# A change to a kernel

A Trainium2 kernel in raw Bass. Each change is traced through the code before it is run; then its result is given, and at the end why.

## The inputs

From the reference program:

~~~python
D_MODEL = 2048
BATCH = 1
SEQ = 256
DEPTH = 2
MLSTM_WIDTH = D_MODEL
MLSTM_HEADS = 4
MLSTM_HEAD_DIM = MLSTM_WIDTH // MLSTM_HEADS
CHUNK = 128
QK_CONV = 5
FGATE_BIAS_LO = 3.0
FGATE_BIAS_HI = 6.0
CONV_WIDTH = D_MODEL
CONV_KERNEL = 31
EPS = 1e-6
_SIZES = (MLSTM_WIDTH,) * 5 + (4 * MLSTM_HEADS,) + (CONV_WIDTH,) * 3 + (D_MODEL,) * 2
N_IN = int(sum(_SIZES))
_OFFSETS = tuple(int(o) for o in np.cumsum(_SIZES)[:-1])
GATE_OFFSET = 5 * MLSTM_WIDTH
kernel_name = "bidir_mlstm_conformer_conv_gated_hybrid"
_drawn_inputs = setup_inputs
def setup_inputs(seed: int = 0) -> dict:
    key = jax.random.key(seed)
    ks = jax.random.split(key, 16)
    f32 = jnp.float32
    L, D, H = DEPTH, D_MODEL, MLSTM_HEADS
    nrm = lambda k, shape, scale: scale * jax.random.normal(k, shape, f32)
    x = nrm(ks[0], (BATCH, SEQ, D), 1.0)
    norm_w = 1.0 + nrm(ks[1], (L, D), 0.02)
    w_in = nrm(ks[2], (L, D, N_IN), D ** -0.5)
    b_in = nrm(ks[3], (L, N_IN), 0.02)
    f_bias = jnp.linspace(FGATE_BIAS_LO, FGATE_BIAS_HI, H, dtype=f32)
    b_in = b_in.at[:, GATE_OFFSET + H:GATE_OFFSET + 2 * H].add(f_bias)
    b_in = b_in.at[:, GATE_OFFSET + 3 * H:GATE_OFFSET + 4 * H].add(f_bias)
    qk_conv_w = nrm(ks[4], (L, QK_CONV, 2 * MLSTM_WIDTH), QK_CONV ** -0.5)
    mlstm_norm_w = 1.0 + nrm(ks[5], (L, MLSTM_WIDTH), 0.02)
    w_a = nrm(ks[6], (L, MLSTM_WIDTH, D), MLSTM_WIDTH ** -0.5)
    dw_w = nrm(ks[7], (L, CONV_KERNEL, CONV_WIDTH), CONV_KERNEL ** -0.5)
    dw_b = nrm(ks[8], (L, CONV_WIDTH), 0.02)
    ln_w = 1.0 + nrm(ks[9], (L, CONV_WIDTH), 0.02)
    ln_b = nrm(ks[10], (L, CONV_WIDTH), 0.02)
    w_b = nrm(ks[11], (L, CONV_WIDTH, D), CONV_WIDTH ** -0.5)
    w_out = nrm(ks[12], (L, D, D), D ** -0.5)
    final_norm_w = 1.0 + nrm(ks[13], (D,), 0.02)
    return {"x": x, "norm_w": norm_w, "w_in": w_in, "b_in": b_in,
            "qk_conv_w": qk_conv_w, "mlstm_norm_w": mlstm_norm_w, "w_a": w_a,
            "dw_w": dw_w, "dw_b": dw_b, "ln_w": ln_w, "ln_b": ln_b, "w_b": w_b,
            "w_out": w_out, "final_norm_w": final_norm_w}
def setup_inputs(seed=0):
    import zlib
    import numpy as np
    out = dict(_drawn_inputs(seed))
    spreads = {}
    factors = {'norm_w': 3.038,
     'mlstm_norm_w': 6.278,
     'dw_b': 5.337,
     'ln_w': 8.0,
     'ln_b': 8.0,
     'final_norm_w': 2.778}
    for name, (base, spread) in spreads.items():
        noise = np.random.default_rng([zlib.crc32(name.encode()), seed]).standard_normal(out[name].shape)
        drawn = base * np.exp(spread * noise) if base else spread * noise
        out[name] = __import__('jax').numpy.asarray(drawn.astype(out[name].dtype))
    for name, factor in factors.items():
        out[name] = (out[name] * factor).astype(out[name].dtype)
    return out
~~~

## The kernel

This version passes the check below. Parts that the changes do not touch are left out, as marked.

~~~python
from contextlib import ExitStack
import concourse.bass as bass
from concourse import mybir
# ... lines 4 to 9 stand in the diff
L = 2
D = 2048
S = 256
ST = S // P
KT = D // P
H = 4
HT = KT // H
# ... lines 17 to 19 left out
PAD = DW_TAPS // 2
CW = S + PAD
SKEW = 112
EPS = 1e-6
NG = 4 * H
GATE0 = 5 * D
GLU_A, GLU_B, Z_B, G_A, G_B = (GATE0 + NG + i * D for i in range(5))
# ... lines 27 to 29 left out
ROW_STEP = 32
MROWS = LOW_AT + 2 * H
QC = 4
KQ = KT // QC
PC = 2 * P
N_GLU, N_HEAD, N_GA, N_ZB, N_GB, N_OUT = KT, 10 * H, KT, KT // 2, KT, KT // 2
# ... lines 36 to 40 left out
AT_OUT = AT_GB + N_GB
NP = AT_OUT + N_OUT
# ... lines 43 to 51 left out
Y_PARTS = ((slice(0, D // 4), slice(D // 4, D // 2), slice(D // 2, D)),
           (slice(D // 2, 3 * D // 4), slice(3 * D // 4, D), slice(0, D // 2)))
class Steps:
    def __init__(self, eng, sem):
        self.eng, self.sem, self.base, self.k, self.outer = eng, sem, 0, 0, []
    def mark(self, instruction):
        instruction.then_inc(self.sem, 1)
        self.k += 1
    def wait(self, back=0):
        self.eng.wait_ge(self.sem, self.base + (self.k - back))
# ... lines 62 to 68 left out
def build_trunk(nc, x, norm_w, w_in, b_in, qk_conv_w, mlstm_norm_w, w_a, dw_w, dw_b,
                ln_w, ln_b, w_b, w_out, final_norm_w, out):
    with ExitStack() as ctx:
        def sb(name, shape, dt=F32):
            return ctx.enter_context(nc.sbuf_tensor(name, shape, dt))
        def sem(name):
            return ctx.enter_context(nc.semaphore(name))
        X = sb("X", [P, KT, S])
        Hs = sb("Hs", [P, KT, 2 * S], F32R)
        YC = sb("YC", [P, KT, 2 * S], F32R)
        sb("SKEW", [P, SKEW])
# ... lines 80 to 86 stand in the diff
        QPAD = sb("QPAD", [P, 2, S + QK_TAPS - 1])
        T = sb("T", [P, 2, 2, S])
        TOP = sb("TOP", [2 * H, S])
        ACC = sb("ACC", [P, 2, S])
        CWT = sb("CWT", [P, 2, DW_TAPS + 1])
        RR = sb("RR", [P, S])
        PAR = sb("PAR", [P, L * PARS + KT])
        IDENT = sb("IDENT", [P, P])
        ONES = sb("ONES", [P, P])
        GBIAS = sb("GBIAS", [2 * NG, L])
        SEL = sb("SEL", [2 * NG, NG])
        PICK = sb("PICK", [2 * NG, 4, 2 * H])
        CCOL = sb("CCOL", [P, ST, 2 * H])
# ... lines 100 to 105 stand in the diff
        NW = sb("NW", [P, KT])
        GS = sb("GS", [P, KT, 2, NG], F32R)
        WH, WL = W[:, :, 0, :, :], W[:, :, 1, :, :]
        K_, V_, SO_ = (HEAD[:, HT * i:HT * (i + 1), :] for i in (0, 2, 3))
# ... lines 110 to 115 stand in the diff
        STACK = M[:, 2 * HT + 3, :]
        C_R, CB_R, EN_R, ENB_R = (STACK[ROW_STEP * i:ROW_STEP * i + 2 * H, :] for i in range(4))
        MR = GS[:, :, :, :].rearrange("p k a g -> p (k a g)")
        XROWS = M[:, :, :].rearrange("p (s a) b -> p s (a b)", s=ST)
        XQ = D // QC
        SQUARES = tuple(b[:].rearrange("p a b -> p (a b)") for b in (EW, QB))
        PROWS = CP[:, 0:(L * PBLK + 1) * P].rearrange("p (b c) -> p b c", c=P)
        ps = ctx.enter_context(nc.psum_tensor("ps", [P, 4, 2 * S], F32))
        px = ctx.enter_context(nc.psum_tensor("px", [P, 4, 2 * S], F32))
# ... lines 125 to 156 left out
        qk_summed, qk_silu = sem("qk_summed"), sem("qk_silu")
        mask_made, hsel_made, hcur_made = sem("mask_made"), sem("hsel_made"), sem("hcur_made")
        mr_clear, mr_made = sem("mr_clear"), sem("mr_made")
        stack_clear = sem("stack_clear")
        scores, m_spread, e_spread = sem("scores"), sem("m_spread"), sem("e_spread")
        e_ready, exp_made, masked = sem("e_ready"), sem("exp_made"), sem("masked")
# ... lines 163 to 169 stand in the diff
        ht_sq, ht_summed, ht_rms = sem("ht_sq"), sem("ht_summed"), sem("ht_rms")
        ht_added, ht_inv, ht_spread = sem("ht_added"), sem("ht_inv"), sem("ht_spread")
        z_silu, ya_made = sem("z_silu"), sem("ya_made")
        ya_hi, ya_lo = sem("ya_hi"), sem("ya_lo")
        ga_sig, gb_sig = sem("ga_sig"), sem("gb_sig")
        conv_made, mean_mm, centred = sem("conv_made"), sem("mean_mm"), sem("centred")
        c_sq, c_added = sem("c_sq"), sem("c_added")
        c_summed, ln_std = sem("c_summed"), sem("ln_std")
# ... lines 178 to 183 left out
        y_rows = [sem(f"y_rows{s}") for s in range(ST)]
# ... lines 185 to 187 left out
        w_in_v = w_in.rearrange("l (k p) n -> l p k n", p=P)
# ... lines 189 to 191 left out
        def param_rows(row, src):
            n, done = src.shape[1], 0
            while done < n:
                at = row + done
                k = min(n - done, P - at % P)
                row_loads.append((PROWS[at % P:at % P + k, ds(at // P, L, PBLK), :],
# ... lines 198 to 223 left out
        def _(sp):
            norm_rows, norm_src = row_loads[0]
            sp.dma_start(norm_rows, norm_src).then_inc(nw_in, 16)
            def load_x(q):
                cols = slice(q * XQ, (q + 1) * XQ)
# ... lines 229 to 235 left out
            def load_first(p):
                load_quarter(w_in_v, 0, (GLU_A, GLU_B)[p % 2], p // QC, p % QC, p // 2)
            def load_pair(w, l, col, n):
                for c in range(QC):
                    load_quarter(w, l, col, n, c)
# ... lines 241 to 246 left out
            sp.wait_ge(x_summed, ST)
            sp.dma_start(GW, w_in_v[0, :, :, GATE0:GATE0 + NG]).then_inc(gate_in, 16)
            for dst, src in row_loads[1:]:
                sp.dma_start(dst, src).then_inc(rows_in, 16)
            sp.wait_ge(gbias_clear, 1)
# ... lines 252 to 259 stand in the diff
                    load_pair(w_in_v, l, GLU_B, l * NP + 1)
                for j in range(1, N_GLU // 2):
                    n = l * NP + AT_GLU + j * 2
                    load_pair(w_in_v, l, j * PC + GLU_A, n)
                    load_pair(w_in_v, l, j * PC + GLU_B, n + 1)
                for h in range(0, H):
                    n = l * NP + AT_HEAD + h * 10
                    sp.wait_ge(v_made, l * H + h + 1)
                    sp.dma_start(VB, b_in[l:l + 1, h * DH + V_T * P:h * DH + V_T * P + DH].partition_broadcast(P)
                                 ).then_inc(v_bias_in, 16)
                    for i, first in enumerate((K_T, Q_T, V_T, O_T, Z_T)):
                        load_pair(w_in_v, l, h * DH + first * P, n + 2 * i)
                        load_pair(w_in_v, l, h * DH + (first * P + PC), n + (2 * i + 1))
                for j in range(0, N_GA // 2):
                    n = l * NP + AT_GA + j * 2
                    load_pair(w_in_v, l, j * PC + G_A, n)
                    load_pair(w_a_v, l, j * PC, n + 1)
                for j in range(0, N_ZB):
                    load_pair(w_in_v, l, j * PC + Z_B, l * NP + AT_ZB + j)
                for j in range(0, N_GB // 2):
                    n = l * NP + AT_GB + j * 2
                    load_pair(w_in_v, l, j * PC + G_B, n)
                    load_pair(w_b_v, l, j * PC, n + 1)
                for j in range(0, N_OUT):
                    load_pair(w_out_v, l, j * PC, l * NP + AT_OUT + j)
            for i in range(3):
                for s in range(ST):
# ... lines 287 to 289 left out
            sp.wait_ge(stored, 3 * 16 * ST)
        @block.gpsimd
        def _(pool):
            steps = Steps(pool, pool_steps)
            steps.mark(nc.gpsimd.memset(IDENT[:], 0.0))
            steps.wait()
# ... lines 296 to 304 left out
            steps.wait()
            pool.sem_inc(pads_made, 1)
            for d in range(2):
                steps.mark(nc.gpsimd.memset(MASK[:, d:d + 1], float(d)))
                steps.wait()
                steps.mark(nc.gpsimd.memset(MASK[0:H, d:d + 1], float(1 - d)))
            steps.wait()
            pool.sem_inc(mask_made, 1)
            for l in range(L):
# ... lines 314 to 316 left out
                with pool.Fori(0, H) as h:
# ... lines 318 to 327 left out
                    pool.wait_ge(pairs_out, l * NP + h * 10 + (AT_HEAD + 8))
                    nc.gpsimd.tensor_tensor(out=VS, in0=VS,
                                            in1=VB.unsqueeze(1).to_broadcast([P, ST, DH]),
                                            op=ALU.add).then_inc(v_made, 1)
        @block.scalar
        def _(act):
            def split_hi(n, c):
                act.wait_ge(raw_in[c], n * 16 + 16)
                act.wait_ge(multiplied, n * QC + (c + 1))
                nc.scalar.copy(WH[:, c, :, :], RAW[:, c, :, :]).then_inc(hi_made, 1)
# ... lines 338 to 349 left out
            def split_rest(n, k, first=1, last=QC):
                for c in range(first, last):
                    split_hi(n + (k + 1), c)
# ... lines 353 to 372 left out
            def square_rows(i):
                for q in range(2 * i, 2 * i + 2):
                    act.wait_ge(x_rows_in[q], 16)
                if i > 0:
                    act.wait_ge(x_summed, i * ST)
                cols = slice(i * D // 2, (i + 1) * D // 2)
                for s in range(ST):
                    at = i * ST + s
                    nc.scalar.activation(SQUARES[s], XROWS[:, s, cols], ACT.Square,
                                         accum_out=R4[:, at:at + 1]).then_inc(x_summed, 1)
            act.sem_inc(cb_lo, 1)
            act.sem_inc(v_made, 1)
# ... lines 385 to 419 left out
            for l in range(L):
# ... lines 421 to 427 left out
                def gates_high():
# ... lines 429 to 431 left out
                    nc.scalar.copy(GS[:, :, 0, :], GW).then_inc(gw_hi, 1)
                def gates_low_half():
                    act.wait_ge(gates_mm, l + 1)
                    nc.scalar.copy(GLOW, px[0:2 * NG, 0, S:2 * S]).then_inc(gates_low, 1)
# ... lines 436 to 442 left out
                if l == 0:
# ... lines 444 to 447 left out
                    nc.scalar.copy(T[:, 0, :, :], ps[:, 0:2, S:2 * S]).then_inc(low_out, 1)
# ... lines 449 to 486 left out
                nc.scalar.activation(A_R, px[0:2 * H, 2, S:2 * S], ACT.Abs)
                nc.scalar.copy(I_R, px[0:2 * H, 2, 0:S]).then_inc(f_abs, 1)
# ... lines 489 to 492 left out
                split_rest(n0, 3)
# ... lines 494 to 498 left out
                with act.Fori(2, N_GLU // 2) as j:
                    n = act.snap(l * NP + j * 2)
# ... lines 501 to 503 left out
                split_hi(l * NP + (AT_HEAD + 1), 0)
                with act.Fori(0, H) as h:
                    n = act.snap(l * NP + AT_HEAD + h * 10)
                    u = act.snap(l * H + h)
                    def bias(first):
                        return lambda t: par(l, h * HT + (B_MAIN + first + t))
                    split_rest(n, 0)
                    low_half(n, 0, bias(K_T))
                    for i, first in enumerate((K_T + 2, Q_T, Q_T + 2, None)):
                        split_rest(n, i + 1, 0, 1)
                        if i == 0:
                            act.wait_ge(e_ready, u + 1)
# ... lines 516 to 530 stand in the diff
                    act.wait_ge(ht_made, u + 1)
                    nc.scalar.activation(EW[:], KV_, ACT.Square).then_inc(ht_sq, 1)
                    split_rest(n, 8, 2)
                    low_half(n, 8, bias(Z_T))
                    split_rest(n, 9, 0, 1)
                    act.wait_ge(ht_summed, u + 1)
                    nc.scalar.activation(R4[:, 0:ST], px[:, 0:ST, 0], ACT.Sqrt, bias=EPSC[:],
                                         scale=1.0 / DH).then_inc(ht_rms, 1)
                    split_rest(n, 9, 1, 2)
                    for i in range(2):
                        if i == 1:
                            split_rest(n, 9, 2)
# ... lines 543 to 545 left out
                        nc.scalar.activation(z, z, ACT.Silu).then_inc(z_silu, 1)
                    split_hi(n + 11, 0)
                    act.wait_ge(ya_made, u + 1)
                    nc.scalar.copy(YC[:, ds(h * HT, HT), 0:S], KV_).then_inc(ya_hi, 1)
                with act.Fori(0, N_GA // 2) as j:
                    n = act.snap(l * NP + AT_GA + j * 2)
                    split_rest(n, 0)
# ... lines 553 to 556 left out
                n = l * NP + AT_ZB
                def zb_bias(j):
                    return lambda t: par(l, B_CONV + 2 * KT + 2 * j + t)
                def silu_zb(j):
                    act.wait_ge(pairs_out, n + (j + 3))
                    z = HEAD[:, 2 * j:2 * j + 2, :]
                    nc.scalar.activation(z, z, ACT.Silu).then_inc(zb_silu, 1)
                def square_c(g):
                    if g >= 2:
                        act.wait_ge(c_added, l * 4 + (g - 1))
# ... lines 567 to 576 left out
                def cb_high(g):
                    act.wait_ge(cb_made, l * 4 + (g + 1))
                    nc.scalar.copy(YC[:, 4 * g:4 * g + 4, 0:S], buf(g)[:]).then_inc(cb_hi, 1)
# ... lines 580 to 592 left out
                act.wait_ge(c_summed, l + 1)
# ... lines 594 to 633 left out
                nc.scalar.copy(Hs[:, 12:16, 0:S], M[:, 12:16, :]).then_inc(m_hi, 1)
# ... lines 635 to 660 left out
            for i in range(2):
                act.wait_ge(y_turned, 2 * i + 2)
                for cols in Y_PARTS[1][2 * i:2 * i + 2 - i]:
                    nc.scalar.activation(XROWS[:, 1, cols], ps[:].rearrange("p a b -> p (a b)")[:, cols],
                                         ACT.Identity, scale=R4[:, 1:2]).then_inc(y_rows[1], 1)
        @block.vector
        def _(dve):
            steps = Steps(dve, dve_steps)
            v = nc.vector
            def split_lo(n, c):
                dve.wait_ge(hi_made, n * QC + (c + 1))
                v.tensor_tensor(WL[:, c, :, :], RAW[:, c, :, :], WH[:, c, :, :].bitcast(F32),
                                ALU.subtract).then_inc(lo_made, 1)
# ... lines 674 to 682 left out
            v.memset(ONES[:], 1.0).then_inc(ones_made, 1)
# ... lines 684 to 691 left out
            steps.wait()
            dve.sem_inc(nw_made, 1)
            def weighed_low(at, d):
                dve.wait_ge(xw_hi, at * N_OUT + (d + 1))
# ... lines 696 to 698 left out
            def copy_duo(d):
# ... lines 700 to 702 left out
                v.tensor_copy(X[:, 2 * d:2 * d + 2, :], x_bank(d)).then_inc(x_copied, 1)
# ... lines 704 to 711 left out
            for at in (LOW_AT, LOW_AT + H):
                steps.wait()
# ... lines 714 to 718 left out
            steps.wait()
# ... lines 720 to 745 left out
            dve.wait_ge(x_summed, 2 * ST)
            v.tensor_tensor(R4[:, 0:ST], R4[:, 0:ST], R4[:, ST:2 * ST], ALU.add).then_inc(x_total, 1)
# ... lines 748 to 750 left out
            v.reciprocal(R4[:, 0:ST], R4[:, 0:ST]).then_inc(inv_made, 1)
# ... lines 752 to 758 left out
            for l in range(L):
# ... lines 760 to 780 left out
                def conv_begin(tile):
                    steps.wait()
# ... lines 783 to 787 left out
                def conv_taps(tile, first, last):
                    for i in range(first, last):
                        k = taps[i]
                        for t in range(2):
                            steps.wait(1)
                            src, w = conv_in(tile + t, k), CWT[:, t, k:k + 1]
                            if i == 0:
                                steps.mark(v.tensor_scalar(ACC[:, t, :], src, w,
                                                           CWT[:, t, DW_TAPS:DW_TAPS + 1],
                                                           ALU.mult, ALU.add))
                            else:
                                dst = src if k == PAD else ACC[:, t, :]
                                steps.mark(v.scalar_tensor_tensor(
                                    out=dst, in0=src, scalar=w, in1=ACC[:, t, :],
                                    op0=ALU.mult, op1=ALU.add))
                def glu_mul(tile, unit):
                    dve.wait_ge(glu_sig, unit)
                    dst = CP[:, ds(tile * CW, 2 * CW)].rearrange("p (t c) -> p t c", c=CW)
# ... lines 806 to 812 left out
                def make_gates():
                    dve.wait_ge(gates_low, l + 1)
                    steps.mark(v.tensor_tensor(GATES, px[0:2 * NG, 0, 0:S], GLOW, ALU.add))
                    steps.wait()
                    steps.mark(v.tensor_tensor(GATES, GATES, RR[0:2 * NG, :], ALU.mult))
                    steps.wait()
# ... lines 819 to 821 left out
                def glu_unbiased(j, unit):
                    dve.wait_ge(glu_sig, unit)
                    steps.wait()
# ... lines 825 to 830 left out
                if l == 0:
                    dve.wait_ge(inv_spread, 1)
                    steps.mark(v.tensor_copy(RR[:], px[:, 1, 0:S]))
                    steps.wait()
# ... lines 835 to 858 left out
                    steps.wait()
                    scaled_out(2, QB[:, 0:2, :])
                else:
# ... lines 862 to 864 left out
                    steps.wait()
# ... lines 866 to 888 left out
                    steps.wait()
# ... lines 890 to 894 left out
                steps.wait()
                dve.wait_ge(f_log, l + 1)
                steps.mark(v.tensor_tensor(F_R, F_R, A_R, ALU.subtract))
                steps.wait()
                steps.mark(v.tensor_tensor_scan(G_R, F_R, Z_R, 0.0, ALU.add, ALU.add))
                steps.wait()
                dve.wait_ge(stack_clear, l + 1)
                steps.mark(v.tensor_tensor(C_R, I_R, G_R, ALU.subtract))
                steps.wait()
                steps.mark(v.tensor_tensor_scan(TOP[:], C_R, C_R, 0.0, ALU.max, ALU.max))
                steps.mark(v.tensor_copy(CB_R, C_R[:, ::-1]))
                steps.wait(1)
                steps.mark(v.scalar_tensor_tensor(out=N_R, in0=G_R, scalar=-1.0, in1=TOP[:],
                                                  op0=ALU.mult, op1=ALU.subtract))
                steps.wait()
                steps.mark(v.tensor_scalar(EN_R, N_R, EXP_CAP, None, ALU.min))
                steps.wait()
# ... lines 912 to 919 left out
                with dve.Fori(0, 2) as i:
                    steps.enter(i, 3 + 4 + 2 * DW_TAPS)
                    n = dve.snap(l * NP + 4 + i * 6)
                    duo = dve.snap(i * 2)
# ... lines 924 to 941 left out
                for d in range(2):
                    at = d * (ROW_STEP + H)
# ... lines 944 to 952 left out
                steps.wait()
# ... lines 954 to 963 left out
                for h in range(H):
                    n = l * NP + AT_HEAD + h * 10
                    u = l * H + h
                    duo = h * 2 + 4
                    def with_taps(k, a, b, first=0):
                        cut = [a + (b - a) * max(c - first, 0) // (3 - first) for c in range(4)]
                        for c in range(first, QC):
                            split_lo(n + (k + 1), c)
                            if c < 3:
                                conv_taps(duo, cut[c], cut[c + 1])
                    def narrow_conv(i, dst, first):
                        dve.wait_ge(pairs_out, n + (i + 3))
                        for tap in range(QK_TAPS):
                            for t in range(2):
                                src = QPAD[:, t, tap:tap + S]
                                w = par(l, h * HT + (QK_W + tap * 2 * KT + first + t))
                                if tap == 0:
                                    steps.mark(v.tensor_scalar(dst[:, t, :], src, w, None, ALU.mult))
                                    continue
                                steps.wait(1)
                                ins = v.scalar_tensor_tensor(out=dst[:, t, :], in0=src, scalar=w,
                                                             in1=dst[:, t, :], op0=ALU.mult,
                                                             op1=ALU.add)
                                if tap == QK_TAPS - 1 and t == 1:
# ... lines 988 to 993 stand in the diff
                    dve.wait_ge(m_spread, u + 1)
                    for d in range(2):
                        for st in range(ST):
                            i = v.tensor_scalar(EW[:, 2 * d + st, :], px[:, 1, d * S:(d + 1) * S],
                                                CCOL[:, st, ds(h + d * H, 1)], 0.0,
                                                ALU.subtract, ALU.max)
# ... lines 1000 to 1017 stand in the diff
                    sc = px[:, 0, :].rearrange("p (a b) -> p a b", a=ST)
                    for d in range(2):
                        dve.wait_ge(masked, u * 2 + (d + 1))
                        i = v.scalar_tensor_tensor(out=QB[:, 2 * d:2 * d + 2, :], in0=sc,
                                                   scalar=float(DH) ** -0.5,
                                                   in1=EW[:, 2 * d:2 * d + 2, :],
# ... lines 1024 to 1026 left out
                    v.tensor_tensor(EW[:, 0:2, :], QB[:, 0:4:2, :], QB[:, 1:4:2, :], ALU.add
                                    ).then_inc(pw_summed, 1)
                    conv_taps(duo, 9, 11)
                    split_lo(n + 6, 1)
                    conv_taps(duo, 11, 13)
                    split_lo(n + 6, 2)
                    conv_taps(duo, 13, 15)
                    split_lo(n + 6, 3)
# ... lines 1035 to 1047 stand in the diff
                    conv_taps(duo, 15, 18)
                    split_lo(n + 7, 2)
                    conv_taps(duo, 18, 20)
                    split_lo(n + 7, 3)
# ... lines 1052 to 1054 left out
                    for d in range(2):
                        q = QB[:, 2 * d:2 * d + 2, :]
                        steps.mark(v.tensor_tensor(q, q, spread(px[:, 0, d * S:(d + 1) * S], 2),
                                                   ALU.mult))
# ... lines 1059 to 1065 stand in the diff
                    dve.wait_ge(o_sig, u * 2 + 2)
                    v.tensor_tensor(KV_, px[:, 2:4, :].rearrange("p a (b c) -> p (a b) c", c=S), SO_,
                                    ALU.mult).then_inc(ht_made, 1)
                    split_lo(n + 9, 1)
                    conv_taps(duo, 24, 26)
                    dve.wait_ge(ht_sq, u + 1)
                    steps.mark(v.tensor_tensor(EW[:, 0:2, :], EW[:, 0:2, :], EW[:, 2:4, :], ALU.add))
                    steps.wait()
                    v.tensor_tensor(EW[:, 0, :], EW[:, 0, :], EW[:, 1, :], ALU.add
                                    ).then_inc(ht_added, 1)
                    split_lo(n + 9, 2)
                    conv_taps(duo, 26, 29)
# ... lines 1078 to 1080 left out
                    v.reciprocal(R4[:, 0:ST], R4[:, 0:ST]).then_inc(ht_inv, 1)
                    one_head(h + 1)
                    split_lo(n + 10, 0)
                    conv_taps(duo, 29, DW_TAPS)
                    split_lo(n + 10, 1)
                    dve.wait_ge(ht_spread, u + 1)
                    steps.mark(v.tensor_tensor(KV_, KV_, spread(px[:, 0, S:2 * S], HT), ALU.mult))
# ... lines 1088 to 1090 left out
                    steps.wait()
                    for t in range(HT):
# ... lines 1093 to 1103 left out
                with dve.Fori(0, 2) as i:
                    steps.enter(i, 4 + 4 + 2 * DW_TAPS)
                    n = dve.snap(l * NP + AT_GA + i * 8)
                    duo = dve.snap(i * 2 + 12)
                    conv_begin(duo)
                    for j in range(4):
                        for k, dst in ((2 * j, QB[:, 0:2, :]), (2 * j + 1, QB[:, 2:4, :])):
# ... lines 1111 to 1113 left out
                            conv_taps(duo, 4 * k, 4 * k + 2)
                            split_lo(n + (k + 1), 2)
                            conv_taps(duo, 4 * k + 2, min(4 * k + 4, DW_TAPS))
                            split_lo(n + (k + 1), 3)
                            pair_out(n, k, dst)
# ... lines 1119 to 1124 left out
                n = l * NP + AT_ZB
# ... lines 1126 to 1133 left out
                def low_c(g):
                    dve.wait_ge(cb_hi, l * 4 + (g + 1))
                    v.tensor_tensor(YC[:, 4 * g:4 * g + 4, S:2 * S], buf(g)[:],
                                    YC[:, 4 * g:4 * g + 4, 0:S].bitcast(F32), ALU.subtract
                                    ).then_inc(cb_lo, 1)
                for g in range(1, 4):
                    steps.wait()
# ... lines 1141 to 1148 stand in the diff
                split_lo(n + 2, 0)
                dve.wait_ge(mean_mm, l + 1)
                steps.mark(v.tensor_scalar(RR[:], px[:, 0, 0:S], 1.0 / D, None, ALU.mult))
                steps.wait()
                for g in range(4):
                    v.tensor_tensor(conv_out(4 * g, 4), conv_out(4 * g, 4), spread(RR[:], 4),
                                    ALU.subtract).then_inc(centred, 1)
                    if g < 2:
                        split_lo(n + 2, g + 1)
                def add_c(g):
                    dve.wait_ge(c_sq, l * 4 + (g + 1))
                    if g > 1:
                        dve.wait_ge(c_added, l * 4 + (g - 1))
                    v.tensor_tensor(EW[:], EW[:], QB[:], ALU.add).then_inc(c_added, 1)
                add_c(1)
                split_lo(n + 2, 3)
                pair_out(n, 1, HEAD[:, 2:4, :])
                add_c(2)
# ... lines 1167 to 1174 stand in the diff
                split_lo(n + 4, 0)
                dve.wait_ge(ln_std, l + 1)
                steps.mark(v.reciprocal(RR[:], RR[:]))
                split_lo(n + 4, 1)
                steps.wait()
# ... lines 1180 to 1201 left out
                def add_b(tile, unit, n, k):
# ... lines 1203 to 1206 left out
                    steps.wait()
                    m = M[:, ds(tile, 2), :]
                    v.tensor_tensor(m, m, QB[:, 2:4, :], ALU.add).then_inc(m_sum, 1)
# ... lines 1210 to 1239 left out
                steps.wait()
# ... lines 1241 to 1249 left out
                for d in range(N_OUT):
# ... lines 1251 to 1258 left out
                    if last:
# ... lines 1260 to 1262 left out
                        for t in range(2):
# ... lines 1264 to 1270 left out
                            v.tensor_tensor(xt, xt, ps[:, 2 + t, S:2 * S], ALU.add).then_inc(tile_low, 1)
                            dve.wait_ge(tile_low, t + 1)
                            v.tensor_tensor(xt, xt, ps[:, 2 + t, 0:S], ALU.add).then_inc(tile_out, 1)
# ... lines 1274 to 1280 left out
            v.reciprocal(R4[:, 0:ST], R4[:, 0:ST]).then_inc(inv_made, 1)
            dve.wait_ge(inv_made, 2)
            for i in range(2):
                dve.wait_ge(y_turned, 2 * i + 1)
                for cols in Y_PARTS[0][2 * i:2 * i + 2 - i]:
                    v.tensor_scalar(XROWS[:, 0, cols], px[:].rearrange("p a b -> p (a b)")[:, cols],
                                    R4[:, 0:1], None, ALU.mult).then_inc(y_rows[0], 1)
        @block.tensor
        def _(pe):
            mm = nc.tensor.matmul
# ... lines 1291 to 1337 left out
            def turn_x(q):
# ... lines 1339 to 1344 left out
                for t in range(q * KQ, (q + 1) * KQ):
                    for s in range(ST):
                        at = (t % 2) * S + s * P
# ... lines 1348 to 1360 left out
            def sum_channels(bank, tiles, done):
                for t, tile in enumerate(tiles):
                    i = mm(px[:, bank, 0:S], ONES[:], tile, start=(t == 0),
                           stop=(t == len(tiles) - 1))
                i.then_inc(done, 1)
# ... lines 1366 to 1377 left out
            for l in range(L):
# ... lines 1379 to 1425 left out
                def sort_gates():
# ... lines 1427 to 1429 left out
                    for kind in range(2):
                        dst = px[0:2 * H, 2, kind * S:(kind + 1) * S]
                        mm(dst, PICK[:, kind, :], GATES, start=True, stop=False)
                        i = mm(dst, PICK[:, kind + 2, :], GATES[:, ::-1], start=False, stop=True)
# ... lines 1434 to 1440 left out
                with pe.Fori(2, N_GLU // 2) as j:
                    n = pe.snap(l * NP + j * 2)
# ... lines 1443 to 1445 left out
                for s in range(ST):
                    i = nc.tensor.transpose(px[:, 3, s * P:(s + 1) * P], STACK[:, s * P:(s + 1) * P],
                                            IDENT[:])
                i.then_inc(ccol_mm, 1)
                with pe.Fori(0, H) as h:
                    n = pe.snap(l * NP + AT_HEAD + h * 10)
                    u = pe.snap(l * H + h)
                    def spread_rms():
                        pe.wait_ge(ht_inv, u + 1)
                        spread_columns(0, S, R4[:, 0:ST], ht_spread)
                    multiply(n, 0, Hs)
                    pe.wait_ge(mr_made, l + 1)
                    pe.wait_ge(hcur_made, u + (l + 1))
                    mm(px[:, 1, :], HCUR[:].to_broadcast([P, P]), MR,
                       start=True, stop=True).then_inc(m_spread, 1)
# ... lines 1461 to 1491 stand in the diff
                    column_sums(px, [EW[:, 0, :]]).then_inc(ht_summed, 1)
                    multiply(n, 9, Hs, late=spread_rms)
                with pe.Fori(0, N_GA // 2) as j:
                    n = pe.snap(l * NP + AT_GA + j * 2)
                    multiply(n, 0, Hs)
                    multiply(n, 1, YC, ya_lo, l * H)
# ... lines 1498 to 1508 stand in the diff
                    multiply(n, 0, Hs)
                    multiply(n, 1, Hs)
                with pe.Fori(0, N_GB // 2) as j:
                    n = pe.snap(l * NP + AT_GB + j * 2)
                    multiply(n, 0, Hs)
                    multiply(n, 1, YC, cb_lo, l * 4 + 1)
                with pe.Fori(0, N_OUT // 2 - l // (L - 1)) as j:
                    n = pe.snap(l * NP + AT_OUT + j * 2)
                    multiply(n, 0, Hs, m_lo, l * 4)
                    multiply(n, 1, Hs)
            def multiply_by_tile(n, act_in):
                for t in range(2):
                    for c in range(QC):
# ... lines 1522 to 1524 left out
                        for kk in range(KQ):
                            kt = c * KQ + kk
                            mm(ps[:, 2 + t, :], WH[:, c, kk, t * P:t * P + P], act_in[:, kt, :],
                               start=(kt == 0), stop=False)
                            i = mm(ps[:, 2 + t, S:2 * S], WL[:, c, kk, t * P:t * P + P],
                                   act_in[:, kt, 0:S], start=False, stop=(kt == KT - 1))
                    i.then_inc(tile_done, 1)
            multiply(L * NP - 2, 0, Hs)
            multiply_by_tile(L * NP - 1, Hs)
            def turn_y(bank, s, first, last):
                for t in range(first, last):
                    i = nc.tensor.transpose(bank[:, t // 4, (t % 4) * P:(t % 4 + 1) * P],
                                            HEAD[:, t, s * P:(s + 1) * P], IDENT[:])
# ... lines 1538 to 1541 left out
            turn_y(px, 0, 0, KT // 2).then_inc(y_turned, 1)
            pe.wait_ge(squared, L * N_OUT + 1)
            column_sums(ps, [EW[:, 3, :]], first=False).then_inc(summed, 1)
            pe.wait_ge(xw_made, L * N_OUT + 1)
            turn_y(ps, 1, KT // 2, KT).then_inc(y_turned, 1)
            turn_y(px, 0, KT // 2, KT).then_inc(y_turned, 1)
# ... lines 1548 to 1569 left out
~~~

## The check

Each version is built for the chip and then run in the instruction-level simulator with its race detector on. The run must end, and the outputs must be finite and agree with the reference within bounds. A version can fail by a data race, a semaphore race, a deadlock, NaN or inf, wrong values, a read of memory that it has not written, or a refusal by the build. The simulator fills memory that was never written with NaN and refuses most reads of bytes that still belong to an earlier tile.

## Change 1, to the kernel above

~~~diff
--- before.py
+++ after.py
@@ -4,6 +4,7 @@
 F32 = mybir.dt.float32
 F32R = mybir.dt.float32r
 ALU = mybir.AluOpType
+AXIS = mybir.AxisListType
 ACT = mybir.ActivationFunctionType
 ds = bass.ds
 P = 128
@@ -80,7 +81,9 @@
         RAW = sb("RAW", [P, QC, KQ, PC])
         W = sb("W", [P, QC, 2, KQ, PC], F32R)
         CP = sb("CP", [P, KT * CW + PAD])
+        m_at = -(-nc.sbuf_base // 32) * 32
         M = sb("M", [P, KT, S])
+        MX = nc.alloc_sbuf_tensor_at("MX", [P, KT, S], F32R, offset=m_at)
         HEAD = sb("HEAD", [P, KT, S])
         QB = sb("QB", [P, HT, S])
         EW = sb("EW", [P, HT, S])
@@ -100,6 +103,7 @@
         ECOL = sb("ECOL", [P, 2, H, ST])
         R4 = sb("R4", [P, 2 * ST])[:]
         EPSC = sb("EPSC", [P, 1])
+        DEN = sb("DEN", [P, 2 * ST])
         HSEL = sb("HSEL", [P, H + 1])
         HCUR = sb("HCUR", [P, 1], F32R)
         MASK = sb("MASK", [2 * H, 2])
@@ -110,6 +114,10 @@
         VS = V_.rearrange("p (s a) b -> p s (a b)", s=ST)
         VB = HEAD[:, HT:HT + 2, :].rearrange("p a b -> p (a b)")
         KV_ = K_
+        KH, KL, QH, QL = (MX[:, HT * i:HT * (i + 1), :] for i in range(4))
+        VH, VL = (MX[:, HT * i:HT * (i + 1), :].rearrange("p (s a) b -> p s (a b)", s=ST)
+                  for i in range(2))
+        AH, AL = QH[:, 0:ST, :], QL[:, 0:ST, :]
         GW = M[:, 2 * HT, :].rearrange("p (k g) -> p k g", k=KT)
         GLOW, GATES = M[0:2 * NG, 2 * HT + 1, :], M[0:2 * NG, 2 * HT + 2, :]
         F_R, A_R, I_R, G_R, Z_R, N_R = (M[0:2 * H, i, :] for i in range(6))
@@ -163,7 +171,9 @@
         heads_seen = sem("heads_seen")
         pw_made, pw_summed = sem("pw_made"), sem("pw_summed")
         dens, dens_inv, dens_spread = sem("dens"), sem("dens_inv"), sem("dens_spread")
-        a_made = sem("a_made")
+        a_made, a_hi, a_lo = sem("a_made"), sem("a_hi"), sem("a_lo")
+        qk_lo = sem("qk_lo")
+        v_hi, v_lo = sem("v_hi"), sem("v_lo")
         v_bias_in = sem("v_bias_in")
         v_made = sem("v_made")
         ht_mm, o_sig, ht_made = sem("ht_mm"), sem("o_sig"), sem("ht_made")
@@ -252,8 +262,6 @@
             sp.dma_start(GBIAS[0:NG, :], b_in[:, GATE0:GATE0 + NG].rearrange("l g -> g l"),
                          allow_slow_non_contiguous=True).then_inc(bias_in, 16)
             for l in range(L):
-                if l > 0:
-                    load_pair(w_in_v, l, GLU_A, l * NP)
                 if l > 0:
                     sp.wait_ge(m_lo, l * 4)
                     sp.dma_start(GW, w_in_v[l, :, :, GATE0:GATE0 + NG]).then_inc(gate_in, 16)
@@ -516,15 +524,22 @@
                             nc.scalar.activation(EW[:], EW[:], ACT.Exp, scale=-1.0
                                                  ).then_inc(exp_made, 1)
                         act.wait_ge(qk_summed, u * 4 + (i + 1))
-                        b = (K_, QB)[i // 2][:, 2 * (i % 2):2 * (i % 2) + 2, :]
+                        duo = slice(2 * (i % 2), 2 * (i % 2) + 2)
+                        b = (K_, QB)[i // 2][:, duo, :]
+                        nc.scalar.activation((KH, QH)[i // 2][:, duo, :], b, ACT.Silu)
                         nc.scalar.activation(b, b, ACT.Silu).then_inc(qk_silu, 1)
                         split_rest(n, i + 1)
                         low_half(n, i + 1, None if first is None else bias(first))
                     split_and_low(n, 5)
                     split_and_low(n, 6, bias(O_T))
+                    act.wait_ge(v_made, u + 2)
+                    nc.scalar.copy(VH, VS).then_inc(v_hi, 1)
                     split_rest(n, 7, 0, 1)
                     sigmoid_out(n, 6, SO_[:, 0:2, :], o_sig)
-                    split_rest(n, 7)
+                    split_rest(n, 7, 1, 2)
+                    act.wait_ge(a_made, u + 1)
+                    nc.scalar.copy(AH, QB[:, 0:ST, :]).then_inc(a_hi, 1)
+                    split_rest(n, 7, 2)
                     low_half(n, 7, bias(O_T + 2))
                     sigmoid_out(n, 7, SO_[:, 2:4, :], o_sig)
                     split_rest(n, 8, 0, 2)
@@ -988,6 +1003,12 @@
                                     ins.then_inc(qk_summed, 1)
                                 else:
                                     steps.mark(ins)
+                    def qk_low(i):
+                        dve.wait_ge(qk_silu, u * 4 + (i + 1))
+                        at = slice(2 * (i % 2), 2 * (i % 2) + 2)
+                        whole, high, low = ((K_, KH, KL), (QB, QH, QL))[i // 2]
+                        v.tensor_tensor(low[:, at, :], whole[:, at, :], high[:, at, :].bitcast(F32),
+                                        ALU.subtract).then_inc(qk_lo, 1)
                     conv_begin(duo)
                     with_taps(0, 0, 1, 1)
                     pair_out(n, 0, QPAD[:, :, 2:2 + S])
@@ -1000,18 +1021,28 @@
                     i.then_inc(e_ready, 1)
                     narrow_conv(0, K_[:, 0:2, :], KT)
                     with_taps(1, 1, 1)
+                    qk_low(0)
                     dve.wait_ge(qk_summed, u * 4 + 1)
                     pair_out(n, 1, QPAD[:, :, 2:2 + S])
                     narrow_conv(1, K_[:, 2:4, :], KT + 2)
                     with_taps(2, 1, 2)
+                    qk_low(1)
                     dve.wait_ge(qk_summed, u * 4 + 2)
                     pair_out(n, 2, QPAD[:, :, 2:2 + S])
                     narrow_conv(2, QB[:, 0:2, :], 0)
                     with_taps(3, 2, 3)
+                    qk_low(2)
                     dve.wait_ge(qk_summed, u * 4 + 3)
                     pair_out(n, 3, QPAD[:, :, 2:2 + S])
                     narrow_conv(3, QB[:, 2:4, :], 2)
-                    with_taps(4, 3, 9)
+                    split_lo(n + 5, 0)
+                    qk_low(3)
+                    conv_taps(duo, 3, 5)
+                    split_lo(n + 5, 1)
+                    conv_taps(duo, 5, 7)
+                    split_lo(n + 5, 2)
+                    conv_taps(duo, 7, 9)
+                    split_lo(n + 5, 3)
                     pair_out(n, 4, VS[:, :, 0:PC])
                     split_lo(n + 6, 0)
                     dve.wait_ge(scores, u + 1)
@@ -1035,13 +1066,15 @@
                     pair_out(n, 5, VS[:, :, PC:2 * PC])
                     split_lo(n + 7, 0)
                     dve.wait_ge(dens, u + 1)
-                    r4, den = (x.rearrange("p (d a s) -> p d a s", d=2, a=1)
-                               for x in (R4, px[:, 1, 0:2 * ST]))
+                    steps.mark(v.tensor_reduce(DEN[:], px[:, 1, :].rearrange("p (a b) -> p a b", b=P),
+                                               AXIS.X, ALU.add))
+                    steps.wait()
+                    r4, den = (x.rearrange("p (d a s) -> p d a s", d=2, a=1) for x in (R4, DEN[:]))
                     steps.mark(v.scalar_tensor_tensor(out=r4, in0=den, scalar=-1.0,
                                                       in1=ECOL[:, :, ds(h, 1), :],
                                                       op0=ALU.mult, op1=ALU.max))
                     steps.wait()
-                    steps.mark(v.tensor_tensor(R4, R4, px[:, 1, 0:2 * ST], ALU.max))
+                    steps.mark(v.tensor_tensor(R4, R4, DEN[:], ALU.max))
                     steps.wait()
                     v.reciprocal(R4, R4).then_inc(dens_inv, 1)
                     split_lo(n + 7, 1)
@@ -1059,7 +1092,14 @@
                     steps.wait()
                     v.tensor_tensor(QB[:, 0:2, :], QB[:, 0:2, :], QB[:, 2:4, :], ALU.add
                                     ).then_inc(a_made, 1)
-                    with_taps(7, 20, 24, 1)
+                    split_lo(n + 8, 1)
+                    dve.wait_ge(v_hi, u + 1)
+                    v.tensor_tensor(VL, VS, VH.bitcast(F32), ALU.subtract).then_inc(v_lo, 1)
+                    dve.wait_ge(a_hi, u + 1)
+                    v.tensor_tensor(AL, QB[:, 0:ST, :], AH.bitcast(F32), ALU.subtract).then_inc(a_lo, 1)
+                    split_lo(n + 8, 2)
+                    conv_taps(duo, 20, 24)
+                    split_lo(n + 8, 3)
                     pair_out(n, 7, SO_[:, 2:4, :])
                     split_lo(n + 9, 0)
                     dve.wait_ge(ht_mm, u + 1)
@@ -1141,8 +1181,9 @@
                     steps.mark(v.tensor_tensor(EW[:], conv_out(0, 4) if g == 1 else EW[:],
                                                conv_out(4 * g, 4), ALU.add))
                 steps.wait()
-                v.tensor_tensor(EW[:, 0:2, :], EW[:, 0:2, :], EW[:, 2:4, :], ALU.add
-                                ).then_inc(conv_made, 1)
+                steps.mark(v.tensor_tensor(EW[:, 0:2, :], EW[:, 0:2, :], EW[:, 2:4, :], ALU.add))
+                steps.wait()
+                v.tensor_tensor(EW[:, 0, :], EW[:, 0, :], EW[:, 1, :], ALU.add).then_inc(conv_made, 1)
                 for c in range(1, QC):
                     split_lo(n + 1, c)
                 pair_out(n, 0, HEAD[:, 0:2, :])
@@ -1167,8 +1208,9 @@
                 split_lo(n + 3, 0)
                 add_c(3)
                 dve.wait_ge(c_added, l * 4 + 3)
-                v.tensor_tensor(EW[:, 0:2, :], EW[:, 0:2, :], EW[:, 2:4, :], ALU.add
-                                ).then_inc(c_added, 1)
+                steps.mark(v.tensor_tensor(EW[:, 0:2, :], EW[:, 0:2, :], EW[:, 2:4, :], ALU.add))
+                steps.wait()
+                v.tensor_tensor(EW[:, 0, :], EW[:, 0, :], EW[:, 1, :], ALU.add).then_inc(c_added, 1)
                 for c in range(1, QC):
                     split_lo(n + 3, c)
                 pair_out(n, 2, HEAD[:, 4:6, :])
@@ -1461,31 +1503,34 @@
                     for k in range(1, 4):
                         multiply(n, k, Hs)
                     multiply_turned(n, 4)
-                    pe.wait_ge(qk_silu, u * 4 + 4)
+                    pe.wait_ge(qk_lo, u * 4 + 4)
                     for s in range(ST):
+                        at, dst = slice(s * P, (s + 1) * P), px[:, 0, s * S:(s + 1) * S]
                         for k in range(HT):
-                            i = mm(px[:, 0, s * S:(s + 1) * S], K_[:, k, s * P:(s + 1) * P],
-                                   QB[:, k, :], start=(k == 0), stop=(k == HT - 1))
+                            mm(dst, KH[:, k, at], QH[:, k, :], start=(k == 0), stop=False)
+                            mm(dst, KH[:, k, at], QL[:, k, :], start=False, stop=False)
+                            i = mm(dst, KL[:, k, at], QH[:, k, :], start=False, stop=(k == HT - 1))
                     i.then_inc(scores, 1)
                     multiply_turned(n, 5)
                     pe.wait_ge(pw_summed, u + 1)
                     for d in range(2):
                         for lt in range(ST):
-                            i = mm(px[:, 1, d * ST + lt:d * ST + lt + 1],
-                                   EW[:, d, lt * P:(lt + 1) * P], ONES[:, 0:1],
-                                   start=True, stop=True)
+                            at = d * S + lt * P
+                            i = nc.tensor.transpose(px[:, 1, at:at + P], EW[:, d, lt * P:(lt + 1) * P],
+                                                    IDENT[:])
                     i.then_inc(dens, 1)
                     multiply(n, 6, Hs)
                     pe.wait_ge(dens_inv, u + 1)
                     spread_columns(0, 0, R4, dens_spread)
                     multiply(n, 7, Hs)
-                    pe.wait_ge(a_made, u + 1)
-                    pe.wait_ge(v_made, u + 2)
+                    pe.wait_ge(a_lo, u + 1)
+                    pe.wait_ge(v_lo, u + 1)
                     for k in range(HT):
+                        at, dst = slice(k * P, (k + 1) * P), px[:, 2 + k // 2, (k % 2) * S:(k % 2 + 1) * S]
                         for s in range(ST):
-                            i = mm(px[:, 2 + k // 2, (k % 2) * S:(k % 2 + 1) * S],
-                                   VS[:, s, k * P:(k + 1) * P], QB[:, s, :],
-                                   start=(s == 0), stop=(s == ST - 1))
+                            mm(dst, VH[:, s, at], AH[:, s, :], start=(s == 0), stop=False)
+                            mm(dst, VH[:, s, at], AL[:, s, :], start=False, stop=False)
+                            i = mm(dst, VL[:, s, at], AH[:, s, :], start=False, stop=(s == ST - 1))
                     i.then_inc(ht_mm, 1)
                     multiply(n, 8, Hs)
                     pe.wait_ge(ht_added, u + 1)
@@ -1498,11 +1543,11 @@
                 n = l * NP + AT_ZB
                 multiply(n, 0, Hs)
                 pe.wait_ge(conv_made, l + 1)
-                sum_channels(0, [EW[:, t, :] for t in range(2)], mean_mm)
+                sum_channels(0, [EW[:, 0, :]], mean_mm)
                 multiply(n, 1, Hs)
                 multiply(n, 2, Hs)
                 pe.wait_ge(c_added, l * 4 + 4)
-                sum_channels(1, [EW[:, t, :] for t in range(2)], c_summed)
+                sum_channels(1, [EW[:, 0, :]], c_summed)
                 multiply(n, 3, Hs)
                 with pe.Fori(2, N_ZB // 2) as j:
                     n = pe.snap(l * NP + AT_ZB + j * 2)
~~~

### Trace

1. The hunks in order.
- `AXIS` is added.
- `m_at` is computed, and `MX`, an F32R tensor of M's shape, is placed at that offset.
- `DEN` [P, 4] is added.
- Views: `KH, KL, QH, QL` are MX tiles 0-3, 4-7, 8-11, 12-15. `VH, VL` cover tiles 0-3 and 4-7. `AH, AL` are tiles 8-9 and 12-13.
- Semaphores `a_hi, a_lo, qk_lo, v_hi, v_lo` are added.
- The SP queue loses `if l > 0: load_pair(w_in_v, l, GLU_A, l * NP)`.
- ScalarE gains a Silu into KH/QH and copies into VH and AH, and `split_rest(n, 7)` is divided.
- VectorE gains `qk_low`, a reduction into DEN, VL and AL, and re-ordered splits and taps.
- VectorE conv sums: EW is folded to one tile, twice.
- TensorE: scores and `ht_mm` become three products each; dens becomes four transposes into px bank 1; `sum_channels` takes one tile.

2. MX over M. `m_at` is `nc.sbuf_base` rounded up to 32, taken just before M is allocated; the shapes and 4-byte size match, so MX is meant as M under a second dtype. KH and KL (tiles 0-7) cover the gate rows F_R..N_R, and QH's tile 11 is STACK. Are those rows still needed? The printed VectorE gate work (G_R, C_R, EN_R) precedes head 0's `qk_summed` on the same queue. TensorE transposes STACK before its head loop. Whether some unprinted reader of STACK runs later cannot be seen.

3. Q and K halves, unit u=0. ScalarE for i=0 waits `qk_summed` >= 1, writes KH[:, 0:2], then writes K_ in place with `qk_silu`. `qk_low(0)` waits `qk_silu` >= 1. Can this wait block the splits that ScalarE needs? VectorE's `with_taps(1, 1, 1)` needs pair n+2's quarters; ScalarE does quarter 0 before the Silu and quarters 1-3 straight after it, and the Silu's input comes from `narrow_conv(0)`, ahead of `with_taps`. For i=3, `split_lo(n + 5, 0)` needs only the quarter made before the Silu, so `qk_low(3)` is served. TensorE waits `qk_lo` >= 4, then 8 for u=1. The KH write carries no increment of its own, but ScalarE's queue is strict FIFO per the Trainium skill's TensorE page, and the later Silu on that queue carries the signal.

4. Does VH overwrite KH while the scores matmuls read it? VH waits `v_made` >= u+2. The pool adds to V after `pairs_out` reaches the value of pair 5's evacuation, which stands after VectorE's `dve.wait_ge(scores, u + 1)`. VL replaces KL on VectorE, also after that wait. AH and AL replace QH and QL later still. The next head's KH is written after `qk_summed`, behind this head's `dve.wait_ge(ht_mm, u + 1)`. The reuse is ordered by those waits.

5. V and A waits. ScalarE: `v_hi`, quarter 0 of n+8, sigmoid, quarter 1, wait `a_made`, `a_hi`, quarters 2-3. VectorE: `a_made`, `split_lo(n + 8, 1)`, wait `v_hi`, wait `a_hi`, quarters 2-3. Each wait's producer stands earlier on the other queue. TensorE waits `a_lo` and `v_lo` before `multiply(n, 8)`. No cycle shows here.

6. Denominators. Four transposes fill px[:, 1, 0:512], one 2 KiB bank. Viewed as [P, 4, 128] and reduced on X, that gives the four sums in the former column order d*ST+lt. DEN is written before `steps.wait()` and its reads. TensorE starts them after `pw_summed`, which follows VectorE's m_spread reads of bank 1. VectorE reads PSUM legally with one tensor input.

7. EW sums. After folding, EW[:, 0, :] is the total, and `sum_channels(..., [EW[:, 0, :]], ...)` has t=0 as both start and stop. `conv_made` still rises by one, and `c_added` still reaches 4 per layer. No count changes.

8. The removed load. In the old SP loop, l=1 loaded pair NP (GLU_A), then in the second `if` waited `m_lo`, loaded GW, and loaded GLU_B as pair NP+1. The GLU loop begins at `range(1, N_GLU // 2)`: pairs 2 to 15. After the change, l=1 supplies pair NP+1 and then NP+2 onward. Is pair NP loaded elsewhere? `load_first` names layer 0 literally (`load_quarter(w_in_v, 0, ...)`), and the diff adds no replacement. The removed block contained no printed wait of its own; what goes with it is 16 counts on each raw_in[c].

9. Who needs those counts? `split_hi(n, c)` does `act.wait_ge(raw_in[c], n * 16 + 16)`. Layer 0 with all NP pairs brings raw_in[c] to NP*16. Pair NP's split wants NP*16+16. The next printed load is pair NP+1. `load_quarter`'s body is left out; if it waits for RAW to be released by pair NP, SP waits on a split that waits on SP, and the hang begins at layer 1's first pair.

10. Suppose instead that `load_quarter` lets NP+1 through early. Its increment would then satisfy pair NP's wait with GLU_B's data, and every later pair would be one off. The totals still fail: layer 1 supplies 1+14=15 GLU pairs out of `N_GLU` = 16, with the remaining groups complete (10 per head, 2 per GA step, and so on). The whole run reaches (2*NP-1)*16 per quarter. The last pair, n=2*NP-1, needs 2*NP*16, and TensorE does use it in `multiply_by_tile(L * NP - 1, Hs)`. The final split never proceeds, the output rows never arrive, and SP's `wait_ge(stored, ...)` never ends. Both possible bodies end in a wait that cannot be met.

11. Weighing. The new split-precision path through MX holds on the printed lines. The missing layer-1 GLU_A load is certain on every schedule, and a shortage of 16 on each raw_in[c] cannot be made up. Wrong data would matter only if the run ended, which it cannot. The forecast is a run that stops in layer 1 with ScalarE waiting on raw_in.

Verdict before the run: it deadlocks (chance of passing: 3 in 100).

### Result

The version deadlocked.

~~~text
DeadlockException: Deadlock detected!
simulate(): machine quiescent with 19 timeline(s) still parked — deadlock:
  core 0 I-14399: parked on SemWait { wait: SyncWait { sync_type: semaphore, id: 114, ant_name: Some("lo_made"), wait_mode: sem_ge_imm, wait_value: Some(421), wait_reg: None }, receive_overhead_ns: 12 }
  core 0 I-1815: parked on SemWait { wait: SyncWait { sync_type: semaphore, id: 148, ant_name: Some("gates_mm"), wait_mode: sem_ge_imm, wait_value: Some(2), wait_reg: None }, receive_overhead_ns: 35 }
  core 0 I-3171: parked on SemWait { wait: SyncWait { sync_type: semaphore, id: 108, ant_name: Some("raw_in0"), wait_mode: sem_ge_imm, wait_value: Some(1680), wait_reg: None }, receive_overhead_ns: 4 }
  core 0 I-8250: parked on SemWait { wait: SyncWait { sync_type: semaphore, id: 113, ant_name: Some("hi_made"), wait_mode: sem_ge_imm, wait_value: Some(417), wait_reg: None }, receive_overhead_ns: 7 }
[cut]
~~~

## Trying a fix

Steps 8 and 9 found it. `raw_in0` at 1680 is `split_hi` for pair 104, which is NP; `hi_made` at 417 is VectorE's split of its first quarter. `gates_mm` and `lo_made` likely wait downstream; the message is cut. A repair must load pair NP before pair NP+1.

~~~diff
--- before.py
+++ after.py
@@ -264,4 +264,5 @@
             for l in range(L):
                 if l > 0:
+                    load_pair(w_in_v, l, GLU_A, l * NP)
                     sp.wait_ge(m_lo, l * 4)
                     sp.dma_start(GW, w_in_v[l, :, :, GATE0:GATE0 + NG]).then_inc(gate_in, 16)
~~~

Pair 104 again brings 16 counts to each `raw_in[c]`, so 1680 is met and the later pairs keep their numbers. The load stands before the `m_lo` wait, as in the passing version, and needs no new space. Layer 0 already ran through the MX path without a stop. What remains is a race or a numerical fault in that path which the deadlock hid; the printed waits order its reuse of tiles, so a pass is likely. Chance of passing: 92 in 100.

The patched version passed the check.

The run confirms that restoring pair NP's load ends the hang, and that the rest of change 1 agrees with the reference in the simulator; the patched version was not run on a chip. The patch cures the fault, since data and counts both return. It gives up only the deletion of that load. Which instructions wait on `lo_made` and `gates_mm` stays a guess at left-out lines. The check called for no other edit.

## Why change 1 failed

The rule comes from the code: a `wait_ge` passes only when enough increments arrive. `split_hi` asks for an absolute count by pair number, so one load for each pair up to and including its own must have arrived. Before the change, the removed block gave layer 1 its first pair.

A chip running this program would hang too: the Trainium skill's hang page lists unsatisfiable semaphore waits among kernel-level causes (not run).

The trace in hindsight. The forecast was right. Step 8 decided it, by listing the loads left for layer 1 after the removed block, and step 9 put the stop at "layer 1's first pair".

Step 9 rested on the left-out body of `load_quarter`. Step 10's other branch, where NP+1 gets through early, did not occur, since quarter 0 would then have reached the count that pair NP waits for. Its end count recounts to 207*16 = 3312 against 208*16 = 3328.

What steps 2 to 7 left open about MX, DEN and the new waits is answered by the patched version, which keeps them and passed the simulator. The words "No count changes" in step 7 hold for the two semaphores it names; `dve_steps` gains one count at each fold, which `steps.mark` and `steps.wait()` keep track of.

To carry over. When a change removes an increment from a semaphore whose waits ask for absolute counts, list the increments that are left. Compare those that can arrive before the first wait after the gap has passed with that wait's count, and the whole total with the last wait's count.
